# A change to a kernel

A Trainium2 kernel in raw Bass. Each change is traced through the code before it is run; then its result is given, and at the end why.

## The inputs

From the reference program:

~~~python
D_MODEL = 1024
BATCH = 1
SEQ = 512
DEPTH = 2
GRID_W = 64
CTX_LEN = 256
EPS = 1e-6
N_MOD = 6
HY_WIDTH = 512
HY_ORDER = 2
HY_BANDS = 16
HY_EMB = 1 + 2 * HY_BANDS
HY_FFN = 64
SHORT_K = 3
HY_FAST_DECAY = 0.3
HY_SLOW_DECAY = 1.5
HY_TARGET = 1e-2
MLA_HEADS = 8
QK_NOPE = 64
QK_ROPE = 32
V_DIM = 64
Q_LORA = 384
KV_LORA = 256
ROPE_PAIRS = QK_ROPE // 4
ROPE_BASE = 10000.0
ATTN_SCALE = (QK_NOPE + QK_ROPE) ** -0.5
Q_BLOCK = 128
N_GROUPS = 8
EXP_PER_GROUP = 8
N_EXPERTS = N_GROUPS * EXP_PER_GROUP
TOP_K = 2
D_EXPERT = 256
MOE_BLOCK = 128
HY_COLS = (HY_ORDER + 1) * HY_WIDTH
MLA_END = HY_COLS + Q_LORA + KV_LORA + QK_ROPE
IN_COLS = MLA_END + 2 * D_MODEL
kernel_name = "hyena_mla_hier_moe_dit_trunk"
~~~

The reference program's inputs, by name, type and shape:

~~~text
x: float32 [1, 512, 1024]
c: float32 [1, 1024]
ctx: float32 [1, 256, 1024]
c_ctx: float32 [1024]
w_ada: float32 [2, 1024, 6144]
b_ada: float32 [2, 6144]
norm1_g: float32 [2, 1024]
w_in: float32 [2, 1024, 4256]
q_norm_g: float32 [2, 384]
kv_norm_g: float32 [2, 256]
w_uq: float32 [2, 384, 768]
w_ukv: float32 [2, 256, 1024]
sc_w: float32 [2, 3, 1536]
sc_b: float32 [2, 1536]
flt_w1: float32 [2, 33, 64]
flt_b1: float32 [2, 64]
flt_freq: float32 [2, 64]
flt_w2: float32 [2, 64, 64]
flt_b2: float32 [2, 64]
flt_w3: float32 [2, 64, 2048]
flt_bias: float32 [2, 2, 512]
w_hy_o: float32 [2, 512, 1024]
w_mla_o: float32 [2, 512, 1024]
w_out: float32 [2, 1024, 1024]
norm2_g: float32 [2, 1024]
w_router_g: float32 [2, 1024, 8]
b_router_g: float32 [2, 8]
w_router_e: float32 [2, 1024, 64]
b_router_e: float32 [2, 64]
w_gate_e: float32 [2, 64, 1024, 256]
w_up_e: float32 [2, 64, 1024, 256]
w_down_e: float32 [2, 64, 256, 1024]
final_g: float32 [1024]
~~~

## The kernel

This version passes the check below. Parts that the changes do not touch are left out, as marked.

~~~python
import itertools
import math
from contextlib import ExitStack, contextmanager
import concourse.bass as bass
from concourse import mybir
import numpy as np
F32 = mybir.dt.float32
I32 = mybir.dt.int32
ACT = mybir.ActivationFunctionType
ALU = mybir.AluOpType
AX = mybir.AxisListType
P = 128
D = 1024
KC = D // P
SEQ, CTX = 512, 256
TOK = SEQ + CTX
XT, CT = SEQ // P, CTX // P
TT = TOK // P
DEPTH = 2
EPS = 1e-6
N_MOD = 6
# ... lines 22 to 38 left out
NE = NG * EG
DE = 256
SLOTS = 64
# ... lines 42 to 56 left out
def layout_constants():
# ... lines 58 to 63 left out
        part = np.arange(n // step)
# ... lines 65 to 83 left out
    pos = np.stack([r.reshape(-1), col.reshape(-1)], axis=-1).astype(f)
# ... lines 85 to 95 left out
    iota = np.zeros((P, 102), f)
# ... lines 97 to 105 left out
def stage(nc, name, signals, buffers=()):
    with ExitStack() as ctx:
        mine = {n: ctx.enter_context(nc.sbuf_tensor(f"{name}_{n}", shape, dt[0] if dt else F32))
                for n, shape, *dt in buffers}
        sems = {n: nc.alloc_semaphore(f"{name}_{n}") for n in signals}
# ... lines 111 to 142 left out
def prepare_stage(nc, m, a, consts, dram, rows_l, rows_g):
# ... lines 144 to 151 left out
    for _, _, t, _ in items:
# ... lines 153 to 165 left out
    sems = ["c_in", "rows_in", "small_in", "w3_in", "decay0_in", "decay1_in", "dft0_in", "dft1_in", "sil_zeroed", "c_turned", "rows_turned", "cols_kept", "sil_done",
# ... lines 167 to 176 left out
    with stage(nc, "prep", sems, bufs) as (block, s):
        loaded, h_out = [s[f"ada{k}_in"] for k in range(RING)], [s["h0_out"], s["h1_out"]]
        taps_of, f, out, ss, rn = s["g"], s["f"], s["out"], s["ss"], s["rn"]
# ... lines 180 to 187 left out
        def _(sp):
# ... lines 189 to 211 left out
            for t in range(TT):
                src = a["x"][0, t * P:(t + 1) * P] if t < XT else a["ctx"][0, (t - XT) * P:(t - XT + 1) * P]
                sp.dma_start(m.resid[:, t], src).then_inc(m.tokens_in, 16)
        @block.tensor
        def _(pe):
# ... lines 217 to 281 left out
            nc.tensor.transpose(m.ps[:, 3, 0:RG_ALL], s["table"][0:RG_ALL, DEPTH], m.ident[0:RG_ALL, 0:RG_ALL]).then_inc(s["c_turned"], 1)
# ... lines 283 to 339 left out
        def _(act):
            def squares(k):
                for g in range(NF):
                    e, q = divmod(g, HC)
                    act.wait_ge(s["f_done"], NF * k + g + 1)
                    if NF * k + g >= 2:
                        act.wait_ge(s["sq_done"], NF * k + g - 1)
                    nc.scalar.activation(s["sq"][:, g % 2, 0:lengths[k]], taps_of[:, k % 2, e, q, 0:lengths[k]], ACT.Square,
                                         accum_out=ss[:, k % 2, g:g + 1]).then_inc(s["sq_done"], 1)
            def root(k):
                act.wait_ge(s["var_done"], k + 1)
                nc.scalar.activation(rn[:, k % 2], s["var"][:], ACT.Sqrt).then_inc(s["root_done"], 1)
# ... lines 352 to 380 left out
            act.dma_start(m.ident[:], consts["ident"]).then_inc(s["c_in"], 16)
# ... lines 382 to 430 left out
        def _(pool):
            for unit, (k, j) in enumerate(units):
# ... lines 433 to 436 left out
                pool.dma_start(dram["h"][l][t][o, :, :, j], out[:, unit % 2]).then_inc(h_out[unit % 2], 16)
# ... lines 438 to 440 left out
        def _(dve):
# ... lines 442 to 453 left out
            def inverse_norm(k):
                r = rn[:, k % 2]
                dve.wait_ge(s["sq_done"], NF * (k + 1))
                nc.vector.memset(taps_of[:, k % 2, 1, :, 0:1], 0.0)
                nc.vector.tensor_scalar_add(s["var"][:], ss[:, k % 2], EPS).then_inc(s["var_done"], 1)
# ... lines 459 to 579 left out
def mod_row(dram, l, t, part):
    return dram["mod"][l, t, part].partition_broadcast(P)
def gain_row(dram, l, t, k):
    return dram["gain"][l, t, k].partition_broadcast(P)
def first_norm_stage(nc, m, dram, prefetch):
    streams = spans(True)
    work = [(t, at // P + j) for t, at, n in streams for j in range(n // P)]
    NT = len(work)
    sems = ["sq_done", "chain", "root_done", "diag_done", "tr_done", "evac_a", "evac_v", "mod_turned", "mod_kept"]
# ... lines 589 to 591 left out
    with stage(nc, "norm1", sems, bufs) as (block, s):
        @block.sync
        def _(sp):
            sp.wait_ge(s["mod_kept"], 1)
            for l in range(DEPTH):
                sp.dma_start(dram["mod"][l].rearrange("t m (c p) -> (t m c) p", p=P), s["mod"][:, l]).then_inc(m.mod_rows, 16)
            sp.dma_start(dram["gain"].rearrange("l t k (c p) -> (l t k c) p", p=P), s["mod"][0:4 * DEPTH * KC, 2]).then_inc(m.mod_rows, 16)
            prefetch(sp)
        @block.scalar
        def _(act):
            def square(j):
                t, tile = work[j]
                act.wait_ge(m.tokens_in, 16 * TT)
                if j >= 1:
                    act.wait_ge(s["sq_done"], j)
                nc.scalar.activation(s["sq"][:], m.resid[:, tile], ACT.Square, accum_out=s["ss"][:, j:j + 1]).then_inc(s["sq_done"], 1)
            def root(j):
                act.wait_ge(s["chain"], 5 * j + 1)
                nc.scalar.activation(s["r"][:, j:j + 1], s["var"][:, j:j + 1], ACT.Sqrt).then_inc(s["root_done"], 1)
            def keep(t, at, n, past):
                for c in range(0, KC, 2):
                    act.wait_ge(s["tr_done"], past)
                    nc.scalar.activation(m.u[:, c, at:at + n], m.ps[:, c, 0:n], ACT.Identity, scale=m.gain[:, 0, t, 0, c:c + 1],
                                         bias=m.mod[:, 0, t, c:c + 1]).then_inc(s["evac_a"], 1)
# ... lines 616 to 627 left out
        def _(pe):
            for l in range(DEPTH):
                nc.tensor.transpose(m.ps[0:2 * N_MOD * KC, 7, l * P:(l + 1) * P], m.mod[:, l].rearrange("p t n -> p (t n)"), m.ident[:])
            nc.tensor.transpose(m.ps[0:4 * DEPTH * KC, 7, 2 * P:3 * P], m.gain.rearrange("p l t k c -> p (l t k c)"),
                                m.ident[:]).then_inc(s["mod_turned"], 1)
# ... lines 633 to 644 left out
        def _(dve):
            link = Chain(dve, s["chain"])
            def scale(j):
                r, var, tmp = (s[name][:, j:j + 1] for name in ("r", "var", "tmp"))
                dve.wait_ge(s["sq_done"], j + 1)
                link(nc.vector.tensor_scalar(var, s["ss"][:, j:j + 1], 1.0 / D, EPS, ALU.mult, ALU.add))
                dve.wait_ge(s["root_done"], j + 1)
                refined_rsqrt(nc, link, r, var, tmp)
                if j >= 2:
                    dve.wait_ge(s["tr_done"], j - 1)
                nc.vector.tensor_scalar_mul(s["diag"][:, j % 2], m.ident[:], r).then_inc(s["diag_done"], 1)
            def keep(t, at, n, past):
                for c in range(1, KC, 2):
                    dve.wait_ge(s["tr_done"], past)
                    nc.vector.tensor_scalar(m.u[:, c, at:at + n], m.ps[:, c, 0:n], m.gain[:, 0, t, 0, c:c + 1], m.mod[:, 0, t, c:c + 1],
                                            ALU.mult, ALU.add).then_inc(s["evac_v"], 1)
            for j in range(2, NT + 2):
                scale(j - 2)
                if j - 1 in ended:
                    keep(*ended[j - 1], j - 1)
BLEND_SIGNALS = ["g_in", *(f"y{j}_in" for j in range(TT)), "weights_spread", "sum_done", "gain_done", "added", "sq_done", "chain", "root_done", "scaled",
                 "tr_done", "evac_a", "evac_v", "out_done", "out_stored"]
ACT_CHUNKS = 4
def blend(nc, m, l, a, dram, s, homes, streams, out):
    work = [(t, at // P + j) for t, at, n in streams for j in range(n // P)]
    NT = len(work)
    final = out is not None
# ... lines 672 to 685 stand in the diff
        sp.wait_ge(s["late_done"], 1)
        for j, (t, tile) in enumerate(work):
            for k in range(2):
                at = k * TOK + tile * P
                sp.dma_start(y[j][:, k], dram["y"][at:at + P]).then_inc(s[f"y{j}_in"], 16)
        if final:
            for j in range(NT):
                sp.wait_ge(s["out_done"], j + 1)
                sp.dma_start(out[0, j * P:(j + 1) * P], homes["o"][:, j]).then_inc(s["out_stored"], 16)
            sp.wait_ge(s["out_stored"], 16 * NT)
    def gpsimd(pool):
# ... lines 697 to 712 stand in the diff
            if j >= 2:
                pe.wait_ge(s["evac_a"], j - 1)
                pe.wait_ge(s["evac_v"], j - 1)
# ... lines 716 to 721 stand in the diff
            if j >= 2 and not final:
# ... lines 723 to 732 stand in the diff
        def scale(j):
            act.wait_ge(s["chain"], 5 * j + 5)
            if j >= 2:
                act.wait_ge(s["tr_done"], j - 1)
            nc.scalar.mul(scaled[:, j % 2], m.resid[:, work[j][1]], r[:, j:j + 1]).then_inc(s["scaled"], 1)
        def keep(j):
            t, tile = work[j]
            act.wait_ge(s["tr_done"], j + 1)
            for c in range(ACT_CHUNKS):
# ... lines 742 to 756 stand in the diff
        def variance(j):
            dve.wait_ge(s["sq_done"], j + 1)
            link(nc.vector.tensor_scalar(var[:, j:j + 1], ss[:, j:j + 1], 1.0 / D, EPS, ALU.mult, ALU.add))
        def refine(j):
            dve.wait_ge(s["root_done"], j + 1)
            refined_rsqrt(nc, link, r[:, j:j + 1], var[:, j:j + 1], tmp[:, j:j + 1])
        def gate(j):
            dve.wait_ge(s["sum_done"], j + 1)
            if j >= 2:
                dve.wait_ge(s["added"], j - 1)
            nc.vector.tensor_tensor(gated[:, j % 2], m.ps[:, 2 * (j % 2):2 * (j % 2) + 2].rearrange("p b n -> p (b n)"), g[:, work[j][0]],
                                    ALU.mult).then_inc(s["gain_done"], 1)
        def add(j):
            dve.wait_ge(s["gain_done"], j + 1)
            resid = m.resid[:, work[j][1]]
            nc.vector.tensor_tensor(resid, resid, gated[:, j % 2], ALU.add).then_inc(s["added"], 1)
        def keep(j):
            t, tile = work[j]
            dve.wait_ge(s["tr_done"], j + 1)
            for c in range(ACT_CHUNKS, KC):
                last = nc.vector.tensor_scalar(homes["u"][:, c, tile * P:(tile + 1) * P], m.ps[:, 4 + 2 * (j % 2) + c // 4, (c % 4) * P:(c % 4 + 1) * P],
# ... lines 778 to 785 stand in the diff
            if j < NT:
                gate(j)
            if 1 <= j <= NT:
# ... lines 789 to 799 stand in the diff
    def run(sp):
        sp.dma_start(w[:, g % 2], w_in[l].rearrange("(c p) n -> p c n", p=P)[:, :, g * HW:(g + 1) * HW]).then_inc(loaded[g % 2], 16)
    return run
def hyena_in_stage(nc, m, l, w_in, streams, early, then):
    n_tok = sum(n for _, _, n in streams)
    tiles = n_tok // P
    NT = 3 * HC
    NP = NT // 2
    H, KH = n_tok // 2, KC // 2
# ... lines 809 to 811 left out
    with stage(nc, f"hyin{l}", ["t1_done", "t2_done", "t3_done", "t4_done", "s1_done", "s2_done", "s3_done", "s4_done",
# ... lines 813 to 817 left out
        s1, s2, s4 = (s["s"][:, k] for k in range(3))
# ... lines 819 to 835 left out
        def _(pool):
            for i in range(NP):
# ... lines 838 to 840 left out
                nc.gpsimd.tensor_tensor(s1, a21, a22, ALU.add).then_inc(s["s1_done"], 1)
                pool.wait_ge(s["s1_done"], i + 1)
                before(pool, "p6_done", i)
                nc.gpsimd.tensor_tensor(s2, s1, a11, ALU.subtract).then_inc(s["s2_done"], 1)
# ... lines 845 to 849 left out
        def _(pe):
# ... lines 851 to 865 left out
            for i in range(NP):
# ... lines 867 to 886 left out
                product(B5, s1, t1).then_inc(s["p5_done"], 1)
# ... lines 888 to 897 left out
        def _(act):
# ... lines 899 to 908 left out
            def middle(k):
# ... lines 910 to 912 left out
                nc.scalar.activation(dst[:, 0:n_tok], s["c"][:, (k // 2) % 2, k % 2], ACT.Identity,
                                     scale=col(R_SCW + NT, k), bias=col(R_SCB, k)).then_inc(s["mid_done"], 1)
# ... lines 915 to 1003 left out
def conv_stage(nc, m, l, streams, consts, dram, early, w_in, latent):
# ... lines 1005 to 1009 left out
    sems = ["dft1_in", "idft0_in", "idft1_in", "h1_in", "fwd_done", "other_done", "z_done", "z_joined", "products_done", "u_done", "sine_done", "dve", "y_done", "inv_done", "evac",
            "latent_done", "raw_done", "wkr_in", "swapped"]
    late = [o == 1 and order0[t, half] == i - 2 for i, (t, _, _, o, half) in enumerate(jobs)]
# ... lines 1013 to 1019 left out
    with stage(nc, f"conv{l}", sems, bufs) as (block, s):
# ... lines 1021 to 1033 left out
        def _(pe):
            def forward(i):
                t, at, n, o, half = jobs[i]
# ... lines 1037 to 1040 left out
                if o:
                    pe.wait_ge(s["evac"], order0[t, half] + 1)
# ... lines 1043 to 1057 left out
            def inverse(i):
                t, at, n, o, half = jobs[i]
# ... lines 1060 to 1153 left out
        def _(dve):
            link = Chain(dve, s["dve"])
            def unfold(i):
                t, at, n, o, half = jobs[i]
# ... lines 1158 to 1171 left out
            def products(i):
                t, at, n, o, half = jobs[i]
# ... lines 1174 to 1193 left out
            def sums(i):
                t, at, n, o, half = jobs[i]
# ... lines 1196 to 1223 left out
            def gate(i):
                t, at, n, o, half = jobs[i]
                dve.wait_ge(s["inv_done"], i + 1)
                b = 4
                if o == 0:
                    x = m.x1[:, at // P:(at + n) // P, half * HALF:(half + 1) * HALF]
                    got = m.ps[:, b:b + n // P // 2].rearrange("p b (q c) -> p (b q) c", q=2)
                    nc.vector.tensor_tensor(x, got, x, ALU.mult).then_inc(s["evac"], 1)
# ... lines 1232 to 1248 left out
def qkv_stage(nc, m, l, w_in, w_ukv, consts, streams_q, latent, values, then):
# ... lines 1250 to 1254 left out
    with stage(nc, f"qkv{l}", ["rope_in", "turned", "sq_done",
                               "sum_done", "dve", "root_done", "diag_done", "rows_done", "norm_done", "key_zeroed"],
               [("sq", [P, QC + KVC, TOK]), ("r", [P, sum(tiles_of)]), ("var", [P, sum(tiles_of)]), ("tmp", [P, sum(tiles_of)]),
                ("diag", [P, sum(tiles_of), P]), ("t", [P, 2, SEQ]), ("g", [P, QC])]) as (block, s):
# ... lines 1259 to 1280 left out
                        last = nc.tensor.matmul(m.ps[:, 4 + k, j:j + 1], s["sq"][:, c, j * P:(j + 1) * P], m.ones[:, 0:1],
                                                start=c == first, stop=c == past - 1)
# ... lines 1283 to 1295 left out
        def _(act):
            nc.scalar.mul(s["g"][:], m.cols[:, l, R_QG:R_QG + QC], SCALE)
            def root(turn, k):
                act.wait_ge(s["dve"], 5 * turn + 1)
                part = slice(k * NQ, k * NQ + tiles_of[k])
                nc.scalar.activation(s["r"][:, part], s["var"][:, part], ACT.Sqrt).then_inc(s["root_done"], 1)
# ... lines 1302 to 1346 left out
def attention_stage(nc, m, l, a, streams_q, early, values_w, then):
# ... lines 1348 to 1370 left out
    with stage(nc, f"attn{l}", ["swapped", "key_copied", "v_done", "v_evac", "proj_done", "rot_done", "proj_act", "rotated",
# ... lines 1372 to 1512 left out
        def _(act):
# ... lines 1514 to 1529 left out
            def exponential(u):
# ... lines 1531 to 1534 left out
                nc.scalar.activation(s["p"][:, u % 4, 0:nk], scores_of(u), ACT.Exp, bias=s["nm"][:, u % 2:u % 2 + 1],
                                     accum_out=s["sum"][:, u % 4:u % 4 + 1]).then_inc(s["exp_done"], 1)
# ... lines 1537 to 1554 left out
        def _(dve):
# ... lines 1556 to 1582 left out
            def output(g):
                i, at, k0, nk, past = groups[g]
                dve.wait_ge(s["pv_done"], g + 1)
                nc.vector.tensor_copy(m.ya[:, i, at:at + GQ], m.ps[:, 6, 0:GQ]).then_inc(s["o_done"], 1)
# ... lines 1587 to 1610 left out
def merge_stage(nc, m, l, a, streams, early, then):
    n_tok = sum(n for _, _, n in streams)
# ... lines 1613 to 1617 left out
    with stage(nc, f"merge{l}", ["t1_done", "t2_done", "t3_done", "t4_done", "s1_done", "s2_done", "s3_done", "s4_done",
# ... lines 1619 to 1623 left out
        def blocks(c):
            a11, a12, a21, a22 = (w[:, c % 2, k * KH:(k + 1) * KH] for k in range(4))
            s1, s2, s4 = (s["s"][:, c % 2, k] for k in range(3))
# ... lines 1627 to 1637 left out
        def _(pool):
            def weight_sums(c):
                a11, a12, a21, a22, s1, s2, s3, s4 = blocks(c)
# ... lines 1641 to 1658 left out
        def _(pe):
# ... lines 1660 to 1663 left out
            def gate_products(c):
                a11, a12, a21, a22, s1, s2, s3, s4 = blocks(c)
# ... lines 1666 to 1679 left out
                product(Z, s1, t1).then_inc(s["p5_done"], 1)
# ... lines 1681 to 1773 left out
def out_stage(nc, m, l, dram, streams, early, picks, then):
    work = [(t, at // P + j) for t, at, n in streams for j in range(n // P)]
    NT = len(work)
# ... lines 1777 to 1779 left out
    with stage(nc, f"out{l}", ["g_in", "mm_done", "prod_done", "added", "sq_done", "chain", "root_done", "gained", "utok_done", "tr_done", "ut_done",
# ... lines 1781 to 1785 left out
        def _(sp):
            sp.wait_ge(m.mod_rows, 16 * (DEPTH + 1))
            for t, _, _ in streams:
                for k, src in enumerate((mod_row(dram, l, t, 2), gain_row(dram, l, t, 1), mod_row(dram, l, t, 3))):
                    sp.dma_start(s["g"][:, t, k], src).then_inc(s["g_in"], 16)
            then(sp)
            for j, (t, tile) in enumerate(work):
                sp.wait_ge(s["utok_done"], j + 1)
                sp.dma_start(dram["u"][tile * P:(tile + 1) * P], s["utok"][:, j % 2]).then_inc(u_out[j % 2], 16)
# ... lines 1795 to 1797 left out
        def _(pe):
# ... lines 1799 to 1813 left out
            for j, (t, tile) in enumerate(work):
                if j >= 2:
                    pe.wait_ge(s["prod_done"], j - 1)
                for half in range(2):
                    if j == 0:
                        pe.wait_ge(loaded[half], 16)
# ... lines 1820 to 1827 left out
        def _(act):
            for j, (t, tile) in enumerate(work):
                act.wait_ge(s["added"], j + 1)
                if j >= 1:
                    act.wait_ge(s["sq_done"], j)
                nc.scalar.activation(s["t"][:], m.resid[:, tile], ACT.Square, accum_out=s["ss"][:, j:j + 1]).then_inc(s["sq_done"], 1)
# ... lines 1834 to 1840 left out
        def _(dve):
# ... lines 1842 to 1845 left out
            dve.wait_ge(s["g_in"], 48 * len(streams))
            for j, (t, tile) in enumerate(work):
# ... lines 1848 to 1851 left out
                nc.vector.tensor_tensor(m.resid[:, tile], m.resid[:, tile], s["t"][:], ALU.add).then_inc(s["added"], 1)
                dve.wait_ge(s["sq_done"], j + 1)
                link(nc.vector.tensor_scalar(var, s["ss"][:, j:j + 1], 1.0 / D, EPS, ALU.mult, ALU.add))
# ... lines 1855 to 1860 left out
                nc.vector.scalar_tensor_tensor(u, m.resid[:, tile], r, s["g"][:, t, 1], ALU.mult, ALU.mult).then_inc(s["gained"], 1)
# ... lines 1862 to 1868 left out
def chip_memory(nc, ctx):
    def sb(name, shape, dtype=F32):
        return ctx.enter_context(nc.sbuf_tensor(name, shape, dtype))
    m = Memory()
    m.resid = sb("resid", [P, TT, D])
    m.tokens_in, m.mod_rows = nc.alloc_semaphore("tokens_in"), nc.alloc_semaphore("mod_rows")
    m.ident = sb("ident", [P, P])
    m.ones = sb("ones", [P, P])
    m.cols = sb("cols", [P, DEPTH, R_ALL])
    m.mod = sb("mod", [P, DEPTH, 2, N_MOD * KC])
# ... lines 1879 to 1882 left out
    m.ps = ctx.enter_context(nc.psum_tensor("ps", [P, 8, 512], F32))
    return m
def mixers(nc, m, l, a, consts, dram, late, begun):
    last = l == DEPTH - 1
    streams = spans(not last)
    def buffer(scope, name, shape):
        return scope.enter_context(nc.sbuf_tensor(f"{name}{l}", shape, F32))
    def signals(name, n):
        return [nc.alloc_semaphore(f"{name}{l}_{k}") for k in range(n)]
# ... lines 1892 to 1919 left out
        m.ya = buffer(whole, "ya", [P, HC, TOK])
# ... lines 1921 to 1952 left out
A_ALL = 2 * TOK
# ... lines 1954 to 1956 left out
IOTA_COLS = 102
ROUTER_LOADS = 6
def router_loads(sp, l, a, consts, picks):
# ... lines 1960 to 1963 left out
    sp.dma_start(picks["bias"][:, 0:NG], a["b_router_g"][l].partition_broadcast(P)).then_inc(loaded, 16)
    sp.dma_start(picks["bias"][:, NG:R], a["b_router_e"][l].partition_broadcast(P)).then_inc(loaded, 16)
    sp.dma_start(picks["triu"][:], consts["triu"]).then_inc(loaded, 16)
    sp.dma_start(picks["iota"][:], consts["iota"]).then_inc(loaded, 16)
def router_stage(nc, m, l, streams, picks, then):
    n_tok = sum(n for _, _, n in streams)
    NT = n_tok // P
    R = NG + NE
    LOW = -3.0e38
    sel, pos, cnt, iota = picks["sel"], picks["pos"], picks["cnt"], picks["iota"]
    bias, triu, lg = picks["bias"], picks["triu"], picks["lg"]
    sems = ["dve",
# ... lines 1976 to 1981 left out
    with stage(nc, f"route{l}", sems, bufs) as (block, s):
# ... lines 1983 to 1987 left out
            nc.tensor.matmul(m.ps[:, 6, 0:NT * NE], m.ones[:], s["before"][:, 0:NT].rearrange("p t e -> p (t e)"), start=False, stop=True)
            last = nc.tensor.matmul(m.ps[:, 7, 0:NE], m.ones[:], s["before"][:, NT], start=True, stop=True)
# ... lines 1990 to 2042 left out
            link(nc.vector.tensor_tensor(s["before"][:, 1], s["before"][:, 0], s["both"][:, 0], ALU.add))
            for j in range(1, NT):
                last = nc.vector.tensor_tensor(s["before"][:, j + 1], s["before"][:, j], s["both"][:, j], ALU.add)
# ... lines 2046 to 2070 left out
            link(nc.vector.tensor_scalar(s["late"][:], listed, -float(TOK), -float(TOK), ALU.is_ge, ALU.mult))
            nc.vector.scalar_tensor_tensor(m.rows[0:SLOTS, 0:NE], listed, float(NO_ROW), s["late"][:], ALU.add, ALU.add)
# ... lines 2073 to 2096 left out
def strided_transposes(nc, ps, src, n, ident):
    for c in range(n):
        last = nc.tensor.transpose(ps[:, c * SLOTS:(c + 1) * SLOTS], src.rearrange("p (q c) -> p c q", c=n)[:, c], ident[0:SLOTS, 0:SLOTS])
# ... lines 2100 to 2107 left out
    load_down(eng, a, l, e, w, down_sem)
def moe_stage(nc, m, l, a, dram, ring, homes, streams, picks, out):
    slots, gu_in, down_in = ring
    wgu, wd = [gate_up_part(w) for w in slots], [down_part(w) for w in slots]
    n_tok = sum(n for _, _, n in streams)
# ... lines 2113 to 2126 stand in the diff
        h, sg = s["gated"][0:SLOTS], s["gated"]
        scratch = s["rows_out"][:].rearrange("p b n -> p (b n)")
        big = scratch[:, 0:2 * NT * NE].rearrange("p (k t e) -> p k t e", k=2, t=NT)
        cmp = scratch[:, 0:NOV * NE].rearrange("p (o e) -> p o e", o=NOV)
        def wait(eng, sem, n):
# ... lines 2132 to 2145 left out
        @block.sync
        def _(sp):
            def next_gate_up(j, b):
                wait(sp, s["gu_done"], j - (RU - 1))
                load_gate_up(sp, a, l, j, slots[b], gu_in[b])
# ... lines 2151 to 2156 stand in the diff
                    next_gate_up(i * RU + b, b % RU)
                    next_down(i * RU + b - 1, b - 1)
            for j in range(NE // RU * RU + 1, NE):
                next_gate_up(j, j % RU)
                next_down(j - 1, (j - 1) % RU)
            next_down(NE - 1, (NE - 1) % RU)
            joined.early_loads(sp)
            late.sync(sp)
            joined.sync(sp)
        @block.gpsimd
        def _(pool):
            def gather(j):
                if j < GR:
                    nc.gpsimd.memset(xg[:, j], 0.0).then_inc(s["zeroed"], 1)
                    pool.wait_ge(s["zeroed"], j + 1)
                else:
                    pool.wait_ge(s["xt_done"], j - (GR - 1))
# ... lines 2174 to 2176 left out
            def scatter(j):
                pool.wait_ge(s["ya"], j + 1)
                pool.wait_ge(s["yb"], j + 1)
# ... lines 2180 to 2190 left out
        def _(pe):
            def x_transposes(j, b, r):
# ... lines 2193 to 2195 left out
                strided_transposes(nc, m.ps[:, 2 + b % 2], xg[:, b % GR], KC, m.ident).then_inc(s["xt_done"], 1)
            def down(j, b, landed):
                wait(pe, down_in[b], landed)
                wait(pe, s["ht_evac"], j + 1)
                wait(pe, s["ya"], j - 1)
                wait(pe, s["yb"], j - 1)
                down_both(nc, m.ps[:, 5 + b % 2], ht[:, b % 2], wd[b]).then_inc(s["down_done"], 1)
            def body(j, b, r):
# ... lines 2204 to 2206 left out
                gate_up(nc, m.ps[:, b % 2], xt[:, b % 2], wgu[b]).then_inc(s["gu_done"], 1)
# ... lines 2208 to 2212 left out
                wait(pe, s["ht_evac"], j)
                pe.sem_inc(s["turns"], 1)
                strided_transposes(nc, m.ps[:, 4], h[:, b % 2], 2, m.ident).then_inc(s["ht_done"], 1)
            def late_lists():
                pe.wait_ge(s["late_slots"], 1)
                for k in range(2):
                    for j in range(NT):
                        last = nc.tensor.matmul(m.ps[0:SLOTS, 7, 0:NOV], s["slot"][:, k, j], s["tag"][:, k, j],
                                                start=k == 0 and j == 0, stop=k == 1 and j == NT - 1)
                last.then_inc(s["late_table"], 1)
# ... lines 2223 to 2228 stand in the diff
            def run(j, b):
                wait(eng, s["down_done"], j + 1)
                if inner(j):
                    eng.wait_ge(scattered[b % 2], (j - (b % 2)) * 8)
                else:
                    wait(eng, scattered[b % 2], 16 * (j // 2))
                copy(y[:, b % 2, half * 512:(half + 1) * 512], m.ps[half * SLOTS:(half + 1) * SLOTS, 5 + b % 2]).then_inc(sem, 1)
            return run
        @block.scalar
# ... lines 2238 to 2244 stand in the diff
                copy(xt[:, b % 2], m.ps[:, 2 + b % 2].rearrange("p (c q) -> p c q", c=KC)).then_inc(s["x_evac"], 1)
            def body(j, b, r):
                wait(act, s["gu_done"], j + 1)
                wait(act, s["h_done"], j - 1)
                nc.scalar.activation(sg[SLOTS:2 * SLOTS, b % 2], m.ps[0:SLOTS, b % 2, 0:DE], ACT.Silu).then_inc(s["silu_done"], 1)
                if inner(j) or j + 1 < NE:
                    x_copy(j + 1, b + 1)
                if inner(j) or j >= 1:
                    y_half(j - 1, (b - 1) % RU)
            x_copy(0, 0)
            rounds(act, body)
            y_half(NE - 1, (NE - 1) % RU)
            late.scalar(act)
# ... lines 2258 to 2264 stand in the diff
                nc.vector.tensor_tensor(h[:, b % 2], m.ps[SLOTS:2 * SLOTS, b % 2, 0:DE], sg[SLOTS:2 * SLOTS, b % 2],
                                        ALU.mult).then_inc(s["h_done"], 1)
                if inner(j) or j >= 1:
                    y_half(j - 1, (b - 1) % RU)
                wait(dve, s["ht_done"], j + 1)
                wait(dve, s["down_done"], j - 1)
                nc.vector.tensor_copy(ht[:, b % 2], m.ps[:, 4, 0:2 * SLOTS].rearrange("p (c q) -> p c q", c=2)).then_inc(s["ht_evac"], 1)
            def over(ap, *shape):
                return ap.broadcast_to([P, *shape])
            def late_slots():
                link = Chain(dve, s["dve"])
                link(nc.vector.tensor_scalar(s["late_base"][:], cnt[:], 1.0 / SLOTS, -0.5 - 0.5 / SLOTS, ALU.mult, ALU.add))
# ... lines 2277 to 2300 left out
                link(nc.vector.tensor_tensor(cmp, over(s["incl"][:, None, :], NOV, NE),
                                             over(iota[:, 64:64 + NOV][:, :, None], NOV, NE), ALU.is_le))
# ... lines 2303 to 2306 left out
            def late_lists():
                link = Chain(dve, s["dve"], LATE_LINKS)
                listed = m.ps[0:SLOTS, 7, 0:NOV]
                dve.wait_ge(s["late_table"], 1)
                link(nc.vector.tensor_scalar(s["late"][:], listed, -float(TOK), -float(TOK), ALU.is_ge, ALU.mult))
# ... lines 2312 to 2317 stand in the diff
            joined.vector(dve)
LATE_LINKS = 19
# ... lines 2320 to 2326 stand in the diff
    xg, xt, h, sg, ht, y = s["xg"][:, 0], s["xt"][:, 0], s["gated"][0:SLOTS, 0], s["gated"][:, 0], s["ht"][:, 0], s["rows_out"][0:SLOTS, 0]
    row, idx = m.rows[0:SLOTS, 0:1], m.table[0:SLOTS, 0:1]
    lanes = Memory()
    def blocks(eng, n, body):
# ... lines 2331 to 2344 left out
    def gpsimd(pool, scattered):
        def body(i):
# ... lines 2347 to 2350 left out
            pool.wait_ge(s["late_y"], i + 1)
# ... lines 2352 to 2361 left out
        pool.sem_inc(s["late_done"], 1)
    def tensor(pe):
        def body(i):
            pe.wait_ge(s["late_g_in"], i * 16 + 16)
            pe.sem_inc(s["turns"], 1)
            strided_transposes(nc, m.ps[:, 0], xg, KC, m.ident).then_inc(s["late_pe"], 1)
# ... lines 2368 to 2372 left out
            strided_transposes(nc, m.ps[:, 2], h, 2, m.ident).then_inc(s["late_pe"], 1)
# ... lines 2374 to 2376 left out
    def scalar(act):
        def body(i):
            act.wait_ge(s["late_pe"], i * 4 + 6)
            nc.scalar.activation(sg[SLOTS:2 * SLOTS], m.ps[0:SLOTS, 1, 0:DE], ACT.Silu).then_inc(s["late_silu"], 1)
        blocks(act, count(act), body)
    def vector(dve):
        def body(i):
            dve.wait_ge(s["late_block"], i + 1)
            nc.vector.tensor_scalar(row, m.rows[0:SLOTS, bass.ds(i + NE, 1)], 0.0, None, ALU.add)
            nc.vector.tensor_scalar(idx, m.table[0:SLOTS, bass.ds(i + NE, 1)], 0.0, None, ALU.add).then_inc(s["late_idx"], 1)
            dve.wait_ge(s["late_pe"], i * 4 + 5)
            nc.vector.tensor_copy(xt, m.ps[:, 0].rearrange("p (c q) -> p c q", c=KC)).then_inc(s["late_x"], 1)
            dve.wait_ge(s["late_silu"], i + 1)
            nc.vector.tensor_tensor(h, m.ps[SLOTS:2 * SLOTS, 1, 0:DE], sg[SLOTS:2 * SLOTS], ALU.mult).then_inc(s["late_h"], 1)
# ... lines 2391 to 2398 stand in the diff
EARLY_EXPERTS = 3
def blend_homes(nc, l, slot_at, base, top, final):
    def at(name, shape, offset):
        return nc.alloc_sbuf_tensor_at(f"{name}{l}", shape, F32, offset=offset)
    row = 4 * D
    y0, y2, y5 = at("y0_", [P, 2, 2, D], slot_at[4]), at("y2_", [P, 3, 2, D], slot_at[1]), at("y5_", [P, 2, D], slot_at[2])
    homes = {"y": [y0[:, 0], y0[:, 1], y2[:, 0], y2[:, 1], y2[:, 2], y5[:]],
             "g": at("blend_g", [P, 2, D], slot_at[2] + 2 * row), "spread": at("spread", [P, TT, 2, P], slot_at[2] + 4 * row),
             "gated": at("blend_gated", [P, 2, D], slot_at[3]), "scaled": at("blend_scaled", [P, 2, D], slot_at[3] + 2 * row),
             "sq": at("blend_sq", [P, D], slot_at[3] + 4 * row)}
    small = at("blend_small", [P, 4, 8], slot_at[3] + 5 * row)
    homes.update({name: small[:, k] for k, name in enumerate(("ss", "var", "tmp", "r"))})
    if final:
        homes["fg"], homes["o"] = at("final_fg", [P, D], slot_at[2]), at("final_o", [P, XT, D], slot_at[0])
    else:
        homes["u"], homes["w_hy"] = at("next_u", [P, KC, TOK], base), at("next_w_hy", [P, 2, KC, HW], top - 2 * KC * HW * 4)
        homes["w_hy_in"] = [nc.alloc_semaphore(f"w_hy_in{l + 1}_{k}") for k in range(2)]
    return homes
def experts(nc, m, l, a, consts, dram, late, out_early, out):
    streams = spans(l < DEPTH - 1)
    n_tok = sum(n for _, _, n in streams)
    with ExitStack() as whole:
# ... lines 2421 to 2430 left out
        def first_round(sp, of):
            for b in of:
                load_expert(sp, a, l, b, slots[b], gu_in[b], down_in[b])
        for b in range(EARLY_EXPERTS):
# ... lines 2435 to 2441 stand in the diff
                picks[name] = until_moe.enter_context(nc.sbuf_tensor(f"pick_{name}{l}", shape, F32))
            def out_prefetch(sp):
                router_loads(sp, l, a, consts, picks)
                first_round(sp, range(EARLY_EXPERTS))
            out_stage(nc, m, l, dram, streams, out_early, picks, out_prefetch)
            late.close()
# ... lines 2448 to 2451 left out
        homes = blend_homes(nc, l, slot_at, base, top, out is not None)
        moe_stage(nc, m, l, a, dram, (slots, gu_in, down_in), homes, streams, picks, out)
    return None if out is not None else {"at": (base, top), **{name: homes[name] for name in ("u", "w_hy", "w_hy_in")}}
def trunk(nc, a, consts, out):
    ended_signals.clear()
    with ExitStack() as ctx:
        m = chip_memory(nc, ctx)
        dram = {"u": nc.dram_tensor("rows_in", [TOK, D], F32).ap(), "y": nc.dram_tensor("rows_out", [A_ALL, D], F32).ap(),
                "mod": nc.dram_tensor("mod_rows", [DEPTH, 2, N_MOD, D], F32).ap(), "gain": nc.dram_tensor("gain_rows", [DEPTH, 2, 2, D], F32).ap(),
                "h": [[nc.dram_tensor(f"transfer{l}_{t}", [2, P, 2, (SEQ, CTX)[t] // P // 2, 2, HW], F32).ap() for t in range(2)]
# ... lines 2462 to 2488 left out
~~~

## The check

Each version is built for the chip and then run in the instruction-level simulator with its race detector on. The run must end, and the outputs must be finite and agree with the reference within bounds. A version can fail by a data race, a semaphore race, a deadlock, NaN or inf, wrong values, a read of memory that it has not written, or a refusal by the build. The simulator fills memory that was never written with NaN and refuses most reads of bytes that still belong to an earlier tile.

## Change 1, to the kernel above

~~~diff
--- before.py
+++ after.py
@@ -672,14 +672,17 @@
     y, g, spread, ss, var, tmp, r = (homes[name] for name in ("y", "g", "spread", "ss", "var", "tmp", "r"))
     gated, scaled, sq = homes["gated"], homes["scaled"], homes["sq"]
     lanes = Memory()
+    def total(j):
+        return m.ps[:, 2 * j:2 * j + 2].rearrange("p b n -> p (b n)") if final else m.resid[:, work[j][1]]
     def early_loads(sp):
         if not final:
             sp.wait_ge(s["down_done"], NE - RU + 2)
             for k in range(2):
                 hyena_in_loads(a["w_in"], l + 1, (homes["w_hy"], homes["w_hy_in"]), k)(sp)
         sp.wait_ge(s["down_done"], NE - 1)
-        for t, _, _ in streams:
-            sp.dma_start(g[:, t], mod_row(dram, l, t, 5)).then_inc(s["g_in"], 16)
+        if not final:
+            for t, _, _ in streams:
+                sp.dma_start(g[:, t], mod_row(dram, l, t, 5)).then_inc(s["g_in"], 16)
         if final:
             sp.dma_start(homes["fg"][:], a["final_g"].partition_broadcast(P)).then_inc(s["g_in"], 16)
     def sync(sp):
@@ -697,16 +700,24 @@
         for j, (t, tile) in enumerate(work):
             for k in range(2):
                 nc.gpsimd.tensor_scalar(spread[:, j, k], m.ident[:], m.weight[:, k, tile:tile + 1], None, ALU.mult).then_inc(s["weights_spread"], 1)
+    def residual(pe, j):
+        for half in range(2):
+            nc.tensor.matmul(m.ps[:, 2 * j + half], m.ident[:], m.resid[:, work[j][1], half * 512:(half + 1) * 512], start=True, stop=False)
+    def upper_residuals(pe):
+        pe.wait_ge(s["yb"], NE)
+        pe.wait_ge(s["ht_evac"], NE)
+        for j in range(NT // 2, NT):
+            residual(pe, j)
     def tensor(pe):
         def sums(j):
             pe.wait_ge(s["weights_spread"], 2 * j + 2)
             pe.wait_ge(s[f"y{j}_in"], 32)
-            if j >= 2:
+            if j >= 2 and not final:
                 pe.wait_ge(s["gain_done"], j - 1)
             for half in range(2):
                 for k in range(2):
-                    last = nc.tensor.matmul(m.ps[:, 2 * (j % 2) + half], spread[:, j, k], y[j][:, k, half * 512:(half + 1) * 512],
-                                            start=k == 0, stop=k == 1)
+                    last = nc.tensor.matmul(m.ps[:, 2 * (j if final else j % 2) + half], spread[:, j, k], y[j][:, k, half * 512:(half + 1) * 512],
+                                            start=k == 0 and not final, stop=k == 1)
             last.then_inc(s["sum_done"], 1)
         def turn(j):
             pe.wait_ge(s["scaled"], j + 1)
@@ -716,6 +727,10 @@
             for c in range(KC):
                 last = nc.tensor.transpose(m.ps[:, 4 + 2 * (j % 2) + c // 4, (c % 4) * P:(c % 4 + 1) * P], scaled[:, j % 2, c * P:(c + 1) * P], m.ident[:])
             last.then_inc(s["tr_done"], 1)
+        if final:
+            pe.wait_ge(s["late_done"], 1)
+            for j in range(NT // 2):
+                residual(pe, j)
         for j in range(NT + 2):
             if j < NT:
                 sums(j)
@@ -723,10 +738,13 @@
                 turn(j - 2)
     def scalar(act):
         def square(j):
-            act.wait_ge(s["added"], j + 1)
+            if final:
+                act.wait_ge(s["sum_done"], j + 1)
+            else:
+                act.wait_ge(s["added"], j + 1)
             if j >= 1:
                 act.wait_ge(s["sq_done"], j)
-            nc.scalar.activation(sq[:], m.resid[:, work[j][1]], ACT.Square, accum_out=ss[:, j:j + 1]).then_inc(s["sq_done"], 1)
+            nc.scalar.activation(sq[:], total(j), ACT.Square, accum_out=ss[:, j:j + 1]).then_inc(s["sq_done"], 1)
         def root(j):
             act.wait_ge(s["chain"], 5 * j + 1)
             nc.scalar.activation(r[:, j:j + 1], var[:, j:j + 1], ACT.Sqrt).then_inc(s["root_done"], 1)
@@ -742,15 +760,20 @@
                 last = nc.scalar.activation(homes["u"][:, c, tile * P:(tile + 1) * P], m.ps[:, 4 + 2 * (j % 2) + c // 4, (c % 4) * P:(c % 4 + 1) * P],
                                             ACT.Identity, scale=m.gain[:, l + 1, t, 0, c:c + 1], bias=m.mod[:, l + 1, t, c:c + 1])
             last.then_inc(s["evac_a"], 1)
+        act.wait_ge(s["down_done"], NE)
         nc.scalar.activation(tmp[:, 0:1], m.ones[:, 0:1], ACT.Sqrt)
+        if final:
+            for j in range(NT):
+                square(j)
+                root(j)
+            return
         for j in range(NT + 2):
             if 1 <= j <= NT:
                 root(j - 1)
-                if not final:
-                    scale(j - 1)
+                scale(j - 1)
             if j < NT:
                 square(j)
-            if j >= 2 and not final:
+            if j >= 2:
                 keep(j - 2)
     def vector(dve):
         link = Chain(dve, s["chain"])
@@ -778,8 +801,15 @@
                                                m.gain[:, l + 1, t, 0, c:c + 1], m.mod[:, l + 1, t, c:c + 1], ALU.mult, ALU.add)
             last.then_inc(s["evac_v"], 1)
         def output(j):
-            nc.vector.scalar_tensor_tensor(homes["o"][:, j], m.resid[:, work[j][1]], r[:, j:j + 1], homes["fg"][:], ALU.mult, ALU.mult).then_inc(s["out_done"], 1)
-        dve.wait_ge(s["g_in"], 16 * (len(streams) + final))
+            nc.vector.scalar_tensor_tensor(homes["o"][:, j], total(j), r[:, j:j + 1], homes["fg"][:], ALU.mult, ALU.mult).then_inc(s["out_done"], 1)
+        if final:
+            dve.wait_ge(s["g_in"], 16)
+            for j in range(NT):
+                variance(j)
+                refine(j)
+                output(j)
+            return
+        dve.wait_ge(s["g_in"], 16 * len(streams))
         for j in range(NT + 2):
             if 1 <= j <= NT:
                 variance(j - 1)
@@ -789,11 +819,10 @@
                 refine(j - 1)
             if j < NT:
                 add(j)
-            if 1 <= j <= NT and final:
-                output(j - 1)
-            if j >= 2 and not final:
+            if j >= 2:
                 keep(j - 2)
     lanes.early_loads, lanes.sync, lanes.gpsimd, lanes.tensor, lanes.scalar, lanes.vector = early_loads, sync, gpsimd, tensor, scalar, vector
+    lanes.upper_residuals = upper_residuals
     return lanes
 def hyena_in_loads(w_in, l, early, g):
     w, loaded = early
@@ -2113,14 +2142,15 @@
     NT = n_tok // P
     NOV = overflow_blocks(n_tok)
     sel, pos, cnt, iota = picks["sel"], picks["pos"], picks["cnt"], picks["iota"]
-    sems = ["g0", "g1", "g2", "s0", "s1", "zeroed", "gu_done", "xt_done", "ht_done", "down_done",
+    gated_rows = out is not None
+    sems = ["g0", "g1", "g2", "s0", "s1", "row_gate_in", "zeroed", "gu_done", "xt_done", "ht_done", "down_done",
             "silu_done", "x_evac", "ya", "h_done", "ht_evac", "yb", "turns", "dve", "late_slots", "late_table", *LATE_SIGNALS, *BLEND_SIGNALS]
     bufs = [("slot", [P, 2, NT, SLOTS]), ("tag", [P, 2, NT, NOV]), ("late_base", [P, NE]), ("incl", [P, NE]),
             ("q", [P, 2, NT]), ("ob", [P, 2, NT]), ("at", [P, 2, NT]), ("oe", [P, NOV]),
             ("late", [SLOTS, NOV]), ("xg", [SLOTS, GR, D]), ("xt", [P, 2, KC, SLOTS]), ("gated", [P, 2, DE]), ("ht", [P, 2, 2, SLOTS]),
-            ("rows_out", [P, 2, D])]
+            ("rows_out", [P, 2, D])] + ([("row_gate", [P, 512])] if gated_rows else [])
     with stage(nc, f"moe{l}", sems, bufs) as (block, s):
-        late = late_experts(nc, m, l, a, dram, s, ring, n_tok)
+        late = late_experts(nc, m, l, a, dram, s, ring, n_tok, gated_rows)
         joined = blend(nc, m, l, a, dram, s, homes, streams, out)
         gathered, scattered = [s["g0"], s["g1"], s["g2"]], [s["s0"], s["s1"]]
         xg, xt, ht, y = s["xg"], s["xt"], s["ht"], s["rows_out"][0:SLOTS]
@@ -2151,6 +2181,10 @@
             def next_down(j, b):
                 wait(sp, s["down_done"], j - (RU - 1))
                 load_down(sp, a, l, j, slots[b], down_in[b])
+            if gated_rows:
+                for half in range(2):
+                    sp.dma_start(s["row_gate"][half * SLOTS:(half + 1) * SLOTS],
+                                 dram["mod"][l, 0, 5, half * 512:(half + 1) * 512].partition_broadcast(SLOTS)).then_inc(s["row_gate_in"], 16)
             next_gate_up(RU, 0)
             with sp.Fori(1, NE // RU) as i:
                 for b in range(1, RU + 1):
@@ -2223,6 +2257,8 @@
             x_transposes(0, 0, 0)
             rounds(pe, body, late_lists)
             down(NE - 1, (NE - 1) % RU, (NE - 1) // RU * 16 + 16)
+            if gated_rows:
+                joined.upper_residuals(pe)
             late.tensor(pe)
             joined.tensor(pe)
         def copy_y(eng, sem, copy, half):
@@ -2238,7 +2274,7 @@
         def _(act):
             def copy(out, in_):
                 return nc.scalar.activation(out, in_, ACT.Copy)
-            y_half = copy_y(act, s["ya"], copy, 0)
+            y_half = (lambda j, b: None) if gated_rows else copy_y(act, s["ya"], copy, 0)
             def x_copy(j, b):
                 wait(act, s["xt_done"], j + 1)
                 wait(act, s["gu_done"], j - 1)
@@ -2258,7 +2294,15 @@
             joined.scalar(act)
         @block.vector
         def _(dve):
-            y_half = copy_y(dve, s["yb"], nc.vector.tensor_copy, 1)
+            def gated(half):
+                return lambda out, in_: nc.vector.tensor_tensor(out, in_, s["row_gate"][half * SLOTS:(half + 1) * SLOTS], ALU.mult)
+            if gated_rows:
+                first_half, second_half = copy_y(dve, s["ya"], gated(0), 0), copy_y(dve, s["yb"], gated(1), 1)
+                def y_half(j, b):
+                    first_half(j, b)
+                    second_half(j, b)
+            else:
+                y_half = copy_y(dve, s["yb"], nc.vector.tensor_copy, 1)
             def body(j, b, r):
                 wait(dve, s["silu_done"], j + 1)
                 wait(dve, s["ht_done"], j - 1)
@@ -2312,6 +2356,8 @@
                 nc.vector.scalar_tensor_tensor(m.rows[0:SLOTS, NE:NE + NOV], listed, float(NO_ROW), s["late"][:], ALU.add, ALU.add)
                 nc.vector.tensor_scalar_add(m.table[0:SLOTS, NE:NE + NOV], listed, float(NO_ROW))
             late_slots()
+            if gated_rows:
+                dve.wait_ge(s["row_gate_in"], 32)
             rounds(dve, body, late_lists)
             y_half(NE - 1, (NE - 1) % RU)
             late.vector(dve)
@@ -2320,7 +2366,7 @@
 LATE_LINKS = 19
 LATE_SIGNALS = ["late_w_in", "late_idx", "late_g_in", "late_sc_out", "late_pe", "late_x", "late_silu", "late_h", "late_ht", "late_y", "late_block",
                 "late_done"]
-def late_experts(nc, m, l, a, dram, s, ring, n_tok):
+def late_experts(nc, m, l, a, dram, s, ring, n_tok, gated_rows):
     NOV = overflow_blocks(n_tok)
     w = ring[0][0]
     wgu, wd = gate_up_part(w), down_part(w)
@@ -2391,8 +2437,13 @@
             dve.wait_ge(s["late_pe"], i * 4 + 7)
             nc.vector.tensor_copy(ht, m.ps[:, 2, 0:2 * SLOTS].rearrange("p (c q) -> p c q", c=2)).then_inc(s["late_ht"], 1)
             dve.wait_ge(s["late_pe"], i * 4 + 8)
-            nc.vector.tensor_copy(y[:, 0:512], m.ps[0:SLOTS, 3])
-            nc.vector.tensor_copy(y[:, 512:D], m.ps[SLOTS:2 * SLOTS, 3]).then_inc(s["late_y"], 1)
+            for half in range(2):
+                part, got = y[:, half * 512:(half + 1) * 512], m.ps[half * SLOTS:(half + 1) * SLOTS, 3]
+                if gated_rows:
+                    last = nc.vector.tensor_tensor(part, got, s["row_gate"][half * SLOTS:(half + 1) * SLOTS], ALU.mult)
+                else:
+                    last = nc.vector.tensor_copy(part, got)
+            last.then_inc(s["late_y"], 1)
         blocks(dve, count(dve), body)
     lanes.sync, lanes.gpsimd, lanes.tensor, lanes.scalar, lanes.vector = sync, gpsimd, tensor, scalar, vector
     return lanes
@@ -2435,7 +2486,7 @@
             ring_buffer(b, "left")
         m.rows = whole.enter_context(nc.sbuf_tensor(f"rows{l}", [P, NE + overflow_blocks(TOK)], I32))
         picks = {name: whole.enter_context(nc.sbuf_tensor(f"pick_{name}{l}", shape, F32))
-                 for name, shape in (("sel", [P, 2, TT, NE]), ("pos", [P, 2, TT]), ("cnt", [P, NE]), ("iota", [P, IOTA_COLS]))}
+                 for name, shape in (("sel", [P, 2, n_tok // P, NE]), ("pos", [P, 2, TT]), ("cnt", [P, NE]), ("iota", [P, IOTA_COLS]))}
         picks["router_in"] = nc.alloc_semaphore(f"router_in{l}")
         with ExitStack() as until_moe:
             for name, shape in (("wr", [P, KC, NG + NE]), ("bias", [P, NG + NE]), ("triu", [P, P]), ("lg", [P, n_tok // P, NG + NE])):
~~~

### Trace

1. The diff, hunk by hunk.
 - `blend`: `total(j)` is PSUM banks 2j and 2j+1 when final. The `g` load is dropped when final, so `g_in` gets one DMA.
 - `residual` and `upper_residuals` are new PE work. `sums` accumulates without `start`, and lower residuals follow `late_done`.
 - `scalar`: `square` waits on `sum_done`, a `down_done` wait is added, and there is a final loop.
 - `vector`: a final loop of `variance`, `refine`, `output`.
 - `moe_stage`: `row_gate` buffer, `row_gate_in`, two SP loads, and both `y` halves on DVE when gated.
 - `late_experts`: the bank 3 copy becomes a multiply.
 - `experts`: `sel` shrinks to `n_tok // P` tiles.

2. Arithmetic. The old final tile was `resid + g * sum(w*y)`, with `g` from `mod_row(dram, l, t, 5)`. Now each expert row is multiplied by `dram["mod"][l, 0, 5, ...]` before it is stored, and the weighted sum lands on the residual. `streams = spans(l < DEPTH - 1)` leaves only the latent stream in the last layer, and `NT * 128` rows go to `out[0]`, so t = 0 and NT = 4. Half 0 of the gate sits on partitions 0–63 and half 1 on 64–127, matching `m.ps[half * SLOTS:(half + 1) * SLOTS]`. Late experts receive the same factor, so no row is missed or gated twice. The formula agrees.

3. Does `row_gate` hold data before it is read? The two loads add 16 + 16, and `dve.wait_ge(s["row_gate_in"], 32)` needs the full count, so no partial sum can meet it. The late use follows on the same engine. The DRAM rows are written in `first_norm_stage` with `m.mod_rows`, and SP already passed `sp.wait_ge(m.mod_rows, 16 * (DEPTH + 1))` in `out_stage`. SP order carries that to the new loads.

4. Operand legality. `nc.vector.tensor_tensor(out, in_, s["row_gate"][...], ALU.mult)` has one PSUM input and one SBUF input, both fp32 and both starting at partition 0 or 64, with output at partition 0. The Trainium skill's PSUM page allows one PSUM tensor input on VectorE. `output` has PSUM `total(j)`, scalar `r` and SBUF `fg`: again one PSUM tensor. Each residual matmul writes 512 fp32 columns, exactly one bank, with `ident` stationary.

5. Moving `ya` to DVE. For j = 0, DVE body 0 makes no `y_half`. Body 1 waits `down_done` 1 and multiplies both halves of bank 5, raising `ya` then `yb` to 1. For the last, `y_half(63, ...)` waits `down_done` 64. Pool's `scatter(j)` waits on both at j + 1, and PE's `down` waits on both at j - 1. Each is still incremented once per expert by one engine. Does a cycle appear? DVE already waited for `down_done` and `scattered` for half 1; half 0 repeats those waits, so no new dependence is formed.

6. ACT loses the copy and its waits. Its remaining reads are banks b%2 after `gu_done` and 2 + b%2 after `xt_done`; its writes are `sg` guarded by `h_done` and `xt` guarded by `gu_done`. None of these needed `down_done`. After the rounds, however, ACT writes `tmp`, which `blend_small` places in `slot_at[3]`, on expert weights. The added `act.wait_ge(s["down_done"], NE)` replaces the lost wait: all 64 experts have finished reading their weights by then. That one is deliberate and necessary, and it holds.

7. Upper residuals, j = 2 and 3: banks 4, 5, 6 and 7. Bank 4 is read by the `ht` copy, covered by `ht_evac` 64. Banks 5 and 6 are read by DVE in both halves; the last `yb` follows the last `ya` in DVE's queue. Bank 7 holds the late lists, read by DVE inside `rounds`, before `y_half(63)`. So `yb` 64 and `ht_evac` 64 cover all four banks. Could this wait block the late loop? DVE raises `yb` 64 before `late.vector`, and it needs only earlier work. It does not block.

8. Lower residuals, j = 0 and 1: banks 0–3. With late blocks, bank 0 is read for `xt`, 1 by Silu and `h`, 2 for `ht`, 3 for `y`; all precede `late_y`. Pool waits `late_y` at i + 1 before its later `late_done`. With no late block, there is no `late_y` to order these readers. But PE has passed `yb` 64 already: DVE's `h(63)` waited on `silu_done` 64, and ACT's last `x_copy` stands before that Silu. Hence ACT's bank 2/3 reads and the bank 0/1 reads are ordered in that case too.

9. Accumulation bits. Each residual uses `start=True` in its own whole bank over 128 partitions, then four spread products per tile use `start=False`, two per bank. Could another `start` clear those bits between? Printed late transposes go to banks 0 and 2, Silu reads bank 1 and `y` reads bank 3; upper banks 4–7 stay untouched, and final skips `turn`. Lower residuals come after the late loop on PE. The sums therefore add to the residual.

10. Final loops by hand. j = 0: `sum_done` 1, square, `sq_done` 1; DVE variance gives `chain` 1; ACT root waits 1; refine brings `chain` to 5; output reads `r` and banks 0–1. j = 3: variance gives 16 = 5·3 + 1, as `root` expects. ACT stops at root j until DVE's variance j, and DVE needs `sq_done` j + 1, which precedes it: no cycle. ACT squaring j + 1 reads other banks than output j; PE's sums go to still other banks, and each tile has its own pair. Is `r` visible to `output` right after `refine`? `first_norm_stage` uses `r` straight after `refined_rsqrt(nc, link, ...)` with no other wait for j < 2; `Chain` itself is left out.

11. `g_in`: final has only `fg`, 16 increments, and DVE waits 16. Non-final waits 32 for two streams. `fg` overlaps `y5`, which four tiles never load. `o` overlaps slot 0's late weights, but `output` follows `late_done` through the sums.

12. `sel` and space. The last layer's `sel` goes from 3072 to 2048 bytes per partition while `row_gate` adds 2048, net +1024. Its `slot` with NT = 4 is 2048 bytes against 3072 in layer 0, and `tag` shrinks too, so this stage is not plainly larger than layer 0's. The full total cannot be formed, since `base` and ring placement are left out. Tiles 0–3 are the only ones visited with NT = 4, although most `sel` uses are unseen. One more semaphore name per layer cannot be totalled either.

13. Forecast: a pass. The riskiest new access is the early residual write into banks 4–7 and 0–3 while other engines finish; `pe.wait_ge(s["yb"], NE)` with `ht_evac`, then `late_done`, closes it. What remains is unseen space and left-out users of `sel`, either of which would be met at build.

Verdict before the run: it passes the check (chance of passing: 86 in 100).

### Result

The version passed the check. It also gave the right result on a Trainium2 chip.

## Why change 1 passed

A near version failed with a data race:

~~~text
RaceCondition: Single-core race (core 0)
WRITE(blend_small1_13161) without proper synchronization with prior op WRITE(w1_3) that updates expert_down1_3 to 176, but this WRITE only waited on expert_down1_3 >= 160 since its last clear or decrement (148 increments before that are not counted). The prior op is SDMA packets on HWDGE queue of SP (qSPDynamicHW) engines 0,1,2,3,4,5,6,7,8,9,10,11,12,13,14,15 (#605 on engine 0).
[cut]
~~~

From that version to this one:

~~~diff
--- before.py
+++ after.py
@@ -761,4 +761,5 @@
                                             ACT.Identity, scale=m.gain[:, l + 1, t, 0, c:c + 1], bias=m.mod[:, l + 1, t, c:c + 1])
             last.then_inc(s["evac_a"], 1)
+        act.wait_ge(s["down_done"], NE)
         nc.scalar.activation(tmp[:, 0:1], m.ones[:, 0:1], ACT.Sqrt)
         if final:
~~~

`blend_small` sits at `slot_at[3] + 5 * row`, on expert weight slot 3, and `tmp` is one of its columns. ACT writes that bytes' new owner in `nc.scalar.activation(tmp[:, 0:1], m.ones[:, 0:1], ACT.Sqrt)`.

In the passing kernel ACT ended its expert work with `y_half(NE - 1, ...)`, whose `wait(eng, s["down_done"], j + 1)` reaches 64. The change makes that call empty on ACT when `gated_rows`, so the order went with the copy. ACT's remaining waits reach `gu_done` 64, but the last `down` of PE is issued after the rounds.

`act.wait_ge(s["down_done"], NE)` restores the order. PE's `down` first waits on `down_in[b]`, then reads the weights, and increments `down_done`; 64 therefore puts every down-weight load into slot 3, and every read of it, before the `tmp` write.

The near version lacks only this line. Its message pairs a write of `blend_small1` with the load into `w1_3` that takes `expert_down1_3` to 176, while the writer had waited only to 160: the eleventh 16-count load was unordered. The message does not print the writing instruction; every other write to `blend_small` follows `sum_done` or DVE's own `down_done` wait of 64, so the `Sqrt` is the one left. The rule comes from the code's overlay and from the DMA page: only the full completion count means the data has landed.

The trace in hindsight. The forecast was right. Step 6 decided it: it saw that ACT's lost copy had carried a wait and that `act.wait_ge(s["down_done"], NE)` replaces it, which the near version's race confirms. The result settles the doubt in step 12 about unseen space and users of `sel`, and the check's view of the PSUM orders in steps 7 to 9 on the paths that the run took. Step 2 rested on the left-out `spans`, step 10 on the left-out `Chain`, and step 12 on left-out users of `sel`.

To carry over. When work moves from one engine to another, list the waits that leave with it and check the first engine's next writes, above all into a buffer laid over memory that a DMA filled. Here the lost `down_done` wait also ordered a tiny warm-up write after the last weight load.
